# A change to a kernel

A Trainium2 kernel in raw Bass. Each change is traced through the code before it is run; then its result is given, and at the end why.

## The inputs

From the reference program:

~~~python
D_MODEL = 1024
BATCH = 1
SEQ = 256
DEPTH = 2
DEC_BATCH = 8
DEC_SEQ = 1
PAST_LEN = 2048
PAGE_SIZE = 128
N_EVEN = (DEPTH + 1) // 2
N_ODD = DEPTH // 2
SSD_HEAD_DIM = 64
SSD_HEADS = 16
D_SSD = SSD_HEADS * SSD_HEAD_DIM
SSD_GROUPS = 4
SSD_HEADS_PER_GROUP = SSD_HEADS // SSD_GROUPS
SSD_STATE = 128
SSD_CONV = 4
SSD_CHUNK = 128
SSD_CONV_DIM = D_SSD + 2 * SSD_GROUPS * SSD_STATE
DT_MIN = 0.001
DT_MAX = 0.1
GMLP_CHUNK = 128
GMLP_GROUPS = 8
D_GMLP = D_MODEL
GMLP_GROUP_DIM = D_GMLP // GMLP_GROUPS
IN_DIM = D_SSD + SSD_CONV_DIM + SSD_HEADS + 2 * D_GMLP
MIX_DIM = D_SSD + D_GMLP
D_CONF = D_MODEL
CONF_KERNEL = 31
D_FF = 2816
N_EXPERTS = 8
TOP_K = 2
RMS_EPS = 1e-6
LN_EPS = 1e-5
kernel_name = "hybrid_ssd_gmlp_conformer_moe_step"
~~~

The reference program's inputs, by name, type and shape:

~~~text
x_prompt: float32 [1, 256, 1024]
x_sample: float32 [8, 1, 1024]
state_ssm: float32 [1, 8, 16, 64, 128]
state_ssd_conv: float32 [1, 8, 3, 2048]
state_conf_conv: float32 [1, 8, 30, 1024]
norm_mix_even: float32 [1, 1024]
w_in_even: float32 [1, 1024, 5136]
ssd_conv_w: float32 [1, 4, 2048]
ssd_conv_b: float32 [1, 2048]
ssd_dt_bias: float32 [1, 16]
ssd_a_log: float32 [1, 16]
ssd_d: float32 [1, 16]
ssd_norm: float32 [1, 1024]
gmlp_ln_g: float32 [1, 1024]
gmlp_ln_b: float32 [1, 1024]
gmlp_w_s: float32 [1, 8, 128, 128]
gmlp_b_s: float32 [1, 8, 128]
w_out_even: float32 [1, 2048, 1024]
norm_ffn_even: float32 [1, 1024]
ffn_w_gate: float32 [1, 1024, 2816]
ffn_w_up: float32 [1, 1024, 2816]
ffn_w_down: float32 [1, 2816, 1024]
norm_mix_odd: float32 [1, 1024]
conf_w1: float32 [1, 1024, 2048]
conf_b1: float32 [1, 2048]
conf_dw_w: float32 [1, 31, 1024]
conf_dw_b: float32 [1, 1024]
conf_ln_g: float32 [1, 1024]
conf_ln_b: float32 [1, 1024]
conf_w2: float32 [1, 1024, 1024]
conf_b2: float32 [1, 1024]
norm_ffn_odd: float32 [1, 1024]
moe_router: float32 [1, 1024, 8]
moe_w_gate: float32 [1, 8, 1024, 2816]
moe_w_up: float32 [1, 8, 1024, 2816]
moe_w_down: float32 [1, 8, 2816, 1024]
final_norm: float32 [1024]
~~~

## The kernel

This version passes the check below. Parts that the changes do not touch are left out, as marked.

~~~python
from contextlib import ExitStack
import concourse.bass as bass
from concourse import mybir
F32 = mybir.dt.float32
I32 = mybir.dt.int32
ALU = mybir.AluOpType
ACT = mybir.ActivationFunctionType
AX = mybir.AxisListType
P = 128
D = 1024
DC = D // P
TP = 256
TS = 8
T = TP + TS
BLK = 3
ROWS = (P, P, TS)
XBC = 16
HEADS = 16
HD = 64
GR = 4
NST = 128
# ... lines 22 to 35 stand in the diff
NEG_BIG = -1e30
PARAMS = (("norm_mix_even", 8), ("ssd_conv_b", 16), ("ssd_norm", 8), ("gmlp_ln_g", 8), ("gmlp_ln_b", 8),
# ... lines 38 to 45 left out
def psum_tiles():
    out = []
    def add(name, *drained):
        out.append((name, drained))
# ... lines 50 to 120 left out
    add("lg", ("lg_ready", 2))
    for i in range(6):
# ... lines 123 to 128 stand in the diff
    RING = 7
    ctx = ExitStack()
    with ctx:
        def sb(name, cols, dt=F32, parts=P):
            return ctx.enter_context(nc.sbuf_tensor(name, [parts, cols], dt))
        sems = {}
        def sem(name):
            if name not in sems:
                sems[name] = ctx.enter_context(nc.semaphore(name))
            return sems[name]
# ... lines 139 to 141 left out
        ring = sb("ring", 4 * 6144)
# ... lines 143 to 146 left out
        ident = sb("ident", P)
        ones = sb("ones", P)
        upper = sb("upper", P)
        supper = sb("supper", P)
        negm = sb("negm", P)
# ... lines 152 to 158 stand in the diff
        bsrow = sb("bsrow", DC * P, parts=1)
        row16 = sb("row16", 16, parts=1)
        region = sb("region", 20800)
        def reg(at, n):
            return region[:, at:at + n]
# ... lines 164 to 216 left out
        CA0 = 7920
# ... lines 218 to 222 left out
        CC = reg(CA0 + 8240, DC * T).rearrange("p (c t) -> p c t", c=DC)
        crw = reg(CA0 + 10352, 1024)
        sgb = reg(CA0 + 11376, 2 * T).rearrange("p (s t) -> p s t", s=2)
        siluG = reg(CA0 + 11904, 2 * T).rearrange("p (s t) -> p s t", s=2)
# ... lines 227 to 241 stand in the diff
        m2 = rt[:, 72:96]
        mask = rt[:, 96:120]
        tmp24 = rt[:, 120:144]
        v12 = rt[:, 144:150]
# ... lines 246 to 264 stand in the diff
            return psum[NUM[name] % RING]
        def filled(eng, name):
            eng.wait_ge(sem("psum_full"), NUM[name] + 1)
# ... lines 268 to 272 left out
        NSM = len(small_steps)
        NBIG = len(big_steps)
        LAST_TILE = [("xbc", 4 * k + 3) for k in range(4)] + [(x, 4 * k + 3) for x in "vuz" for k in range(2)]
# ... lines 276 to 280 left out
        STEP = {}
# ... lines 282 to 287 left out
        SLOT_BASE = [arrived[f"w_slot{s}"] for s in range(4)]
        SLOT_USES = [len(range(s, LOADS, 4)) for s in range(4)]
        for s in range(4):
            sem(f"w_slot{s}")
# ... lines 292 to 298 left out
        bc = lambda ap, axis, shape: ap.unsqueeze(axis).broadcast_to(shape)
        block = ctx.enter_context(nc.Block())
        @block.sync
        def _(sp):
# ... lines 303 to 328 left out
            for s in small_steps + big_steps:
                n, slot, name, _ = STEP[s]
                dst = wview(s)
                if n == 0:
                    sp.wait_ge(sem("x_loaded"), 48)
# ... lines 334 to 336 left out
                elif n < NSM + 2:
                    sp.wait_ge(sem("fst_stored"), 16)
                    sp.wait_ge(sem("vrow_stored"), 16)
                    sp.wait_ge(sem("crow_stored"), 32)
# ... lines 341 to 361 left out
                for to, of in pieces:
                    sp.dma_start(to, of).then_inc(sem(name), 16)
# ... lines 364 to 366 left out
                if n == 2:
                    sp.dma_start(wrt[:, :].rearrange("p (c e) -> p c e", c=DC),
                                  i["moe_router"][0].rearrange("(c p) e -> p c e", p=P)).then_inc(sem("router_loaded"), 16)
                    sp.dma_start(bsrow[0:1, :], i["gmlp_b_s"].rearrange("a g t -> a (g t)")).then_inc(sem("bs_loaded"), 16)
                    sp.dma_start(o["ssd_conv_sample"][0, :, 0:2, :], i["state_ssd_conv"][0, :, 1:3, :]).then_inc(
# ... lines 372 to 403 stand in the diff
            order = [0]
            def then(ins):
                order[0] += 1
                ins.then_inc(sem("pool_step"), 1)
                pool.wait_ge(sem("pool_step"), order[0])
            then(g.memset(ident[:, :], 0.0))
            g.affine_select(out=ident[:, :], in_=ident[:, :], compare_op=ALU.not_equal, fill=1.0, base=0,
                            pattern=[[-1, P]], channel_multiplier=1).then_inc(sem("ident_ready"), 1)
            g.memset(ones[:, :], 1.0).then_inc(sem("ones_ready"), 1)
            then(g.memset(esel, 0.0))
            g.affine_select(out=esel.rearrange("h c (s m) -> h c s m", s=2),
                            in_=esel.rearrange("h c (s m) -> h c s m", s=2), compare_op=ALU.not_equal, fill=1.0,
                            base=0, pattern=[[-2, DC], [-1, 2], [0, HD]],
                            channel_multiplier=1).then_inc(sem("esel_ready"), 1)
            then(g.memset(bsel, 0.0))
            g.affine_select(out=bsel, in_=bsel, compare_op=ALU.not_equal, fill=1.0, base=0,
                            pattern=[[-1, TS], [0, P]], channel_multiplier=1).then_inc(sem("const_ready"), 1)
            then(g.memset(upper[:, :], 1.0))
            g.affine_select(out=upper[:, :], in_=upper[:, :], compare_op=ALU.is_ge, fill=0.0, base=0,
                            pattern=[[1, P]], channel_multiplier=-1).then_inc(sem("const_ready"), 1)
            then(g.memset(supper[:, :], 1.0))
            g.affine_select(out=supper[:, :], in_=supper[:, :], compare_op=ALU.is_gt, fill=0.0, base=0,
                            pattern=[[1, P]], channel_multiplier=-1).then_inc(sem("const_ready"), 1)
# ... lines 427 to 433 stand in the diff
                            pattern=[[0, DC], [-1, P]], channel_multiplier=1).then_inc(sem("wsn_ready"), 1)
# ... lines 435 to 443 left out
            def decay(b):
                pool.wait_ge(sem(f"st_loaded{b % 4}"), 16 * (b // 4 + 1))
                s = st[:, b % 4]
                g.tensor_tensor(s, s, bc(drv[:, :, 8 + b], 2, [P, DC, NST]), ALU.mult).then_inc(sem("st_decayed"), 1)
# ... lines 448 to 464 left out
            last.then_inc(sem("ctmp_ready"), 1)
            for n, c in enumerate(POOL_CHUNKS):
                pool.wait_ge(sem("ca_ready"), c + 1)
                dst = CC[:, c, 0:TP]
# ... lines 469 to 479 left out
            g.affine_select(out=ltm.rearrange("p (e j) -> p e j", e=EXP), in_=ltm.rearrange("p (e j) -> p e j", e=EXP),
                            compare_op=ALU.is_gt, fill=0.0, base=0, pattern=[[1, EXP], [-1, EXP]],
                            channel_multiplier=0).then_inc(sem("route_const"), 1)
# ... lines 483 to 488 stand in the diff
                pool.wait_ge(sem(f"st_stored{b}"), 32)
# ... lines 490 to 496 left out
        def _(act):
# ... lines 498 to 517 left out
            for k in range(2):
                filled(act, ("wsT", k))
                a.activation(wsT[:, 512 * k:512 * (k + 1)], tile(("wsT", k))[:, :], ACT.Copy).then_inc(
                    sem("wsT_ready"), 1)
            filled(act, "cbufT")
            a.activation(cbuf, tile("cbufT")[:, 0:384].rearrange("p (c k) -> p c k", c=XBC), ACT.Copy).then_inc(
                sem("cbuf_ready"), 1)
            for c in range(XBC + 2):
                if c < XBC:
                    filled(act, ("xbc", c))
                    a.activation(raw[:, c, 3:3 + T], tile(("xbc", c))[:, 0:T], ACT.Copy).then_inc(sem("raw_ready"), 1)
# ... lines 529 to 662 left out
            for k in range(2):
                filled(act, ("crw", k))
                a.activation(crw[0:38, 512 * k:512 * (k + 1)], tile(("crw", k))[0:38, :], ACT.Copy).then_inc(
# ... lines 666 to 688 left out
            for k in range(6):
                filled(act, ("xt2", k))
                n = ROWS[k // 2]
                a.activation(acc[0:n, k // 2, 512 * (k % 2):512 * (k % 2) + 512], tile(("xt2", k))[0:n, :],
                             ACT.Copy).then_inc(sem("acc_ready"), 1)
            for k in range(6):
# ... lines 695 to 697 left out
                n = ROWS[k // 2]
                a.activation(htok[0:n, k // 2, 512 * (k % 2):512 * (k % 2) + 512], tile(("ht", k))[0:n, :],
# ... lines 700 to 728 stand in the diff
                a.activation(ssum[0:n, k:k + 1], ssum[0:n, k:k + 1], ACT.Sqrt, scale=1.0 / D,
                             bias=eps[0:n, 0:1]).then_inc(sem("fin_root"), 1)
            yp = o["y_prompt"][0].rearrange("(k p) d -> p k d", p=P)
            for k in range(BLK):
                act.wait_ge(sem("out_ready"), k + 1)
                dst = yp[:, k] if k < 2 else o["y_sample"].rearrange("b s d -> (b s) d")
                act.dma_start(dst, acc[0:ROWS[k], k, :]).then_inc(sem("y_stored"), 16)
        @block.vector
        def _(dve):
            v = nc.vector
            order = [0]
            def then(ins):
                order[0] += 1
                ins.then_inc(sem("dve_step"), 1)
                dve.wait_ge(sem("dve_step"), order[0])
            def after(ins):
                order[0] += 1
                ins.then_inc(sem("dve_step"), 1)
            def reach():
                dve.wait_ge(sem("dve_step"), order[0])
# ... lines 749 to 761 left out
            for k in range(6):
# ... lines 763 to 765 left out
                v.tensor_copy(XT[:, 4 * (k % 2):4 * (k % 2) + 4, P * (k // 2):P * (k // 2) + n], src).then_inc(
# ... lines 767 to 1000 left out
                v.tensor_tensor(CC[:, c, :], CC[:, c, :], rstd[:, :], ALU.mult).then_inc(sem("cc_norm"), 1)
# ... lines 1002 to 1012 stand in the diff
            filled(dve, "lg")
# ... lines 1014 to 1016 left out
            dve.wait_ge(sem("route_const"), 2)
# ... lines 1018 to 1039 left out
            v.tensor_tensor(v12[:, 0:3], v12[:, 0:3], v12[:, 3:6], ALU.subtract).then_inc(sem("gate_diff"), 1)
# ... lines 1041 to 1049 left out
            after(v.tensor_copy(cnt, tile("pos")[:, 24:32]))
            v.tensor_scalar(posm, tile("pos")[:, 0:24], 1000.0, None, ALU.add).then_inc(sem("pos_ready"), 1)
# ... lines 1052 to 1119 stand in the diff
                dve.wait_ge(sem("fin_root"), k + 1)
                r = ssum[0:n, k:k + 1]
# ... lines 1122 to 1125 left out
        def _(pe):
            mm, tr = nc.tensor.matmul, nc.tensor.transpose
            turn = [0]
            def claim(name):
# ... lines 1130 to 1132 left out
                if n >= RING:
                    for s, value in TILES[n - RING][1]:
                        pe.wait_ge(sem(s), value)
# ... lines 1136 to 1138 left out
            def weights(step):
                _, _, name, value = STEP[step]
                pe.wait_ge(sem(name), value)
# ... lines 1142 to 1149 left out
            def stat(name, ready, first, SQ, c, n=DC):
# ... lines 1151 to 1153 left out
                pe.wait_ge(sem(ready), first + c + 1)
# ... lines 1155 to 1205 left out
            for k in range(4):
                ps = claim(("crow", k))
                for j in range(4):
                    ins = tr(ps[0:11, P * j:P * (j + 1)], raw[:, 4 * k + j, T - 8:T + 3], ident[:, :])
                done(ins)
            def sample_bc(k):
# ... lines 1212 to 1218 stand in the diff
                w = weights(("in", 4112 + 512 * s)).rearrange("p (c n) -> p c n", c=DC)
                for j in range(4):
# ... lines 1221 to 1457 left out
            for k in range(BLK):
                mm(ps[:, 8 * k:8 * k + 8], supper[:, :], mask[:, 8 * k:8 * k + 8], start=True, stop=k == 0)
                for b in range(k):
                    mm(ps[:, 8 * k:8 * k + 8], ones[:, :], mask[:, 8 * b:8 * b + 8], start=False, stop=b == k - 1)
            for b in range(BLK):
# ... lines 1463 to 1538 stand in the diff
        'gmlp_w_s', 'gmlp_b_s', 'w_out_even', 'norm_ffn_even', 'ffn_w_gate', 'ffn_w_up', 'ffn_w_down',
# ... lines 1540 to 1551 left out
    arrays, ins, outs = {}, {}, {}
# ... lines 1553 to 1555 left out
        ins[name] = nc.dram_tensor(f"in_{name}_dram", a.shape, _mybir.dt.from_np(a.dtype), kind="ExternalInput").ap()
# ... lines 1557 to 1561 left out
~~~

## The check

Each version is built for the chip and then run in the instruction-level simulator with its race detector on. The run must end, and the outputs must be finite and agree with the reference within bounds. A version can fail by a data race, a semaphore race, a deadlock, NaN or inf, wrong values, a read of memory that it has not written, or a refusal by the build. The simulator fills memory that was never written with NaN and refuses most reads of bytes that still belong to an earlier tile. The race detector takes semaphore waits and drains, with what follows from them, as order. Queue order serves between TensorE's matmuls and transposes, except in the row-tile case below; on another engine it does not order a compute instruction's write after an earlier compute instruction's read, whatever the distance. It also counts as data races, when nothing orders them, two engines on one PSUM bank and 32-partition quadrant, reads included; two matmuls from different row tiles of one tiling mode into one bank and quadrant; and two Pool instructions in which different Q7 cores both read or both write the same 16 partitions, the cores being counted from each operand's start partition. A wait on an engine's compute instruction covers its earlier compute instructions. Most reads of SBUF or PSUM bytes last written under another tensor's name are refused, padding included.

## Change 1, to the kernel above

~~~diff
--- before.py
+++ after.py
@@ -22,14 +22,23 @@
 FF = 2816
 FC = FF // P
 EXP = 8
-CAP = 112
-ROUNDS = 3
+SEQ_RANK = (0, 4, 1, 5, 2, 3, 6, 7)
+SEQ_CAP = (128, 64, 128, 64, 128, 128, 64, 64)
+STATIC = 7
+XROUNDS = 4
+PIECES = 24
+MSLOT = 3072
+QCH = 352
+QALL = 4 * QCH
+DBLK = ((0, 2), (2, 5), (5, 8), (8, 11))
+GATE_DONE = (2, 6, 12, 16)
+UP_DONE = (4, 8, 14, 18)
 KC = 31
 POOL_CHUNKS = (0,)
 PE_CHUNKS = (3, 6)
 DVE_CHUNKS = (1, 2, 4, 5, 7)
 DIAGS = 40
-ITEMS = EXP * ROUNDS
+ITEMS = 1 + EXP * XROUNDS
 LOADS = FF // 256
 RMS_EPS = 1e-6
 LN_EPS = 1e-5
@@ -123,6 +132,34 @@
         add(("ht", i), ("htok_ready", i + 1))
     add("pos", ("pos_ready", 1))
     return out
+def bank_uses():
+    at = [1, 1]
+    out = []
+    for s in range(EXP + 1):
+        cap = SEQ_CAP[min(s, EXP - 1)]
+        def use(*banks):
+            got = tuple(at[b - 4] if b in banks else None for b in (4, 5))
+            for b in banks:
+                at[b - 4] += 1
+            return got
+        item = {"start": tuple(at)}
+        if s:
+            item["selT"] = use(4)
+        item["T0"] = use(4) if cap == 64 else use(4, 5)
+        if s:
+            item["scat"] = use(4, 5)
+            use(4, 5)
+            use(4, 5)
+        item["T1"] = use(5) if cap == 64 else use(4, 5)
+        item["T2"] = use(4) if cap == 64 else use(4, 5)
+        item["gather"] = use(4, 5)
+        item["T3"] = use(5) if cap == 64 else use(4, 5)
+        out.append(item)
+    return out
+USES = bank_uses()
+STEP4 = USES[EXP]["start"][0] - USES[EXP - 1]["start"][0]
+STEP5 = USES[EXP]["start"][1] - USES[EXP - 1]["start"][1]
+MULS = [sum(4 * SEQ_CAP[k] // 64 for k in range(s)) for s in range(EXP + 1)]
 def build(nc, i, o):
     TILES = psum_tiles()
     NUM = {name: n for n, (name, _) in enumerate(TILES)}
@@ -152,7 +189,8 @@
         bselt = sb("bselt", TS * P, parts=TS)
         bsel = bselt[0:TS, :].rearrange("k (b m) -> k b m", b=TS)
         par = sb("par", 512)
-        iota = sb("iota", CAP)
+        iota = sb("iota", P)
+        iota64 = sb("iota64", P)
         rstd = sb("rstd", T)
         muS = sb("muS", T)
         eps = sb("eps", 2)
@@ -227,15 +265,19 @@
         ctail = reg(CA0 + 12432, 64)
         ptmp = siluG.rearrange("p s t -> p (s t)")[:, 0:2 * TP].rearrange("p (s t) -> p s t", s=2)
         htok = reg(0, 3072).rearrange("p (k d) -> p k d", k=BLK)
-        acc = reg(CA0, 3072).rearrange("p (k d) -> p k d", k=BLK)
-        ysb = reg(CA0 + 3072, 1024)
-        xg = reg(CA0 + 4096, DC * CAP).rearrange("p (c j) -> p c j", c=DC)
-        Sel = reg(CA0 + 4992, BLK * CAP).rearrange("p (k j) -> p k j", k=BLK)
-        SelG = reg(CA0 + 5328, BLK * CAP).rearrange("p (k j) -> p k j", k=BLK)
-        SelGT = reg(CA0 + 5664, BLK * P)
-        hact = reg(CA0 + 6048, 4 * CAP).rearrange("p (s f j) -> p s f j", s=2, f=2)
-        sgm = reg(CA0 + 6496, 4 * CAP).rearrange("p (s f j) -> p s f j", s=2, f=2)
-        rt = reg(CA0 + 6944, 1152)
+        act_sb = reg(3072, 2 * QALL).rearrange("p (r q) -> p r q", r=2)
+        fsq = reg(3072, 1024)
+        hTt = reg(5888, 2816)
+        hT128 = hTt.rearrange("p (b r j) -> p b r j", r=2, j=P)
+        hT64 = hTt[:, 0:1408].rearrange("p (b r j) -> p b r j", r=2, j=64)
+        acc = reg(8704, 3072).rearrange("p (k d) -> p k d", k=BLK)
+        ysb = reg(11776, 1024)
+        xg = reg(12800, 1024).rearrange("p (c j) -> p c j", c=DC)
+        Sel = reg(13824, BLK * P).rearrange("p (k j) -> p k j", k=BLK)
+        SelG = reg(14208, BLK * P).rearrange("p (k j) -> p k j", k=BLK)
+        SelGT = reg(14592, BLK * P)
+        sgm = reg(14976, 2 * QCH).rearrange("p (s j) -> p s j", s=2)
+        rt = reg(15680, 1408)
         L = rt[:, 0:24]
         rank = rt[:, 24:48]
         m1 = rt[:, 48:72]
@@ -246,19 +288,29 @@
         gt12 = rt[:, 150:162]
         valid = rt[:, 162:165]
         cnt = rt[:, 165:173]
-        nrf = rt[:, 173:176]
+        nrf = rt[:, 173:179]
         cmp1 = rt[:, 192:384]
         cmp2 = rt[:, 384:576]
         ltm = rt[:, 576:640]
         posm = rt[:, 640:664]
         gate = rt[:, 664:688]
-        NT = ITEMS + 2
+        NT = EXP + EXP * XROUNDS + 1
         ptab = rt[:, 700:700 + 3 * NT].rearrange("p (k n) -> p k n", k=BLK)
-        gtab = rt[:, 800:800 + 3 * NT].rearrange("p (k n) -> p k n", k=BLK)
-        ssum = rt[:, 900:903]
-        fgain = reg(CA0 + 8096, 1024)
-        fsq = reg(3072, 1024)
-        tint = sb("tint", 2, I32, parts=1)
+        gtab = rt[:, 830:830 + 3 * NT].rearrange("p (k n) -> p k n", k=BLK)
+        ssum = rt[:, 960:963]
+        eidx = rt[:, 964:972]
+        seqr = rt[:, 972:980]
+        capv = rt[:, 980:988]
+        key = rt[:, 988:996]
+        rank8 = rt[:, 996:1004]
+        ordf = rt[:, 1004:1012]
+        over = rt[:, 1012:1020]
+        pm = rt[:, 1020:1044]
+        gm = rt[:, 1044:1068]
+        perm = rt[:, 1072:1136]
+        pt1 = rt[:, 1136:1328]
+        fgain = reg(17088, 1024)
+        tint = sb("tint", 10, I32, parts=1)
         psum = [ctx.enter_context(nc.psum_tensor(f"ps{b}", [P, 512], F32)) for b in range(8)]
         STAT = psum[7]
         def tile(name):
@@ -372,32 +424,49 @@
                         sem("moved"), 16)
                     sp.dma_start(o["conf_conv_sample"][0, :, 0:29, :], i["state_conf_conv"][0, :, 1:30, :]).then_inc(
                         sem("moved"), 16)
-            def expert(e, t, first=False):
-                g = i["moe_w_gate"][0, bass.ds(e, 1)].rearrange("a (c p) n -> p (a c) n", p=P)
-                u = i["moe_w_up"][0, bass.ds(e, 1)].rearrange("a (c p) n -> p (a c) n", p=P)
-                d = i["moe_w_down"][0, bass.ds(e, 1)].rearrange("a (f p) n -> p (a f) n", p=P)
-                for k in range(LOADS):
-                    slot = k % 4
-                    last = k - 4 if k >= 4 else ((LOADS - 1 - k) // 4 * 4 + k) - LOADS
-                    if first and last < 0:
-                        filled(sp, LAST_TILE[last])
-                    else:
-                        sp.wait_ge(sem("w_used"), t * LOADS + (last + 1))
-                    dst = ring[:, 6144 * slot:6144 * (slot + 1)]
-                    for j, (to, of) in enumerate((
-                            (dst[:, 0:2048].rearrange("p (c n) -> p c n", c=DC), g[:, :, 256 * k:256 * (k + 1)]),
-                            (dst[:, 2048:4096].rearrange("p (c n) -> p c n", c=DC), u[:, :, 256 * k:256 * (k + 1)]),
-                            (dst[:, 4096:6144].rearrange("p (f n) -> p f n", f=2), d[:, 2 * k:2 * k + 2, :]))):
-                        sp.dma_start(to, of).then_inc(sem(f"w_slot{slot}"), 16)
-            expert(0, 0, first=True)
-            with sp.Fori(1, EXP) as e:
-                expert(e, e)
+            def expert(e, seq, begun=True):
+                g = i["moe_w_gate"][0, bass.ds(e, 1)].rearrange("a (c p) (r q) -> p (a c) r q", p=P, r=2)
+                u = i["moe_w_up"][0, bass.ds(e, 1)].rearrange("a (c p) (r q) -> p (a c) r q", p=P, r=2)
+                d = i["moe_w_down"][0, bass.ds(e, 1)].rearrange("a (b p) n -> p (a b) n", p=P)
+                def load_up(n, k):
+                    for m, w in ((0, g), (1, u)):
+                        for j in range(2):
+                            at = n + 2 * m + j
+                            slot = at % 8
+                            if begun or at >= 8:
+                                sp.wait_ge(sem("w_used"), seq * PIECES + (at - 7))
+                            dst = ring[:, MSLOT * slot:MSLOT * slot + 2816].rearrange("p (c r q) -> p c r q", c=4, r=2)
+                            for r in range(2):
+                                sp.dma_start(dst[:, :, r, :], w[:, 4 * j:4 * j + 4, r, QCH * k:QCH * (k + 1)]).then_inc(
+                                    sem(f"mw{slot}"), 16)
+                def load_down(n, k):
+                    b0, b1 = DBLK[k]
+                    for r in range(2):
+                        slot = (n + r) % 8
+                        if begun or n + r >= 8:
+                            sp.wait_ge(sem("w_used"), seq * PIECES + (n + r - 7))
+                        dst = ring[:, MSLOT * slot:MSLOT * slot + 1024 * (b1 - b0)].rearrange("p (b n) -> p b n", b=b1 - b0)
+                        sp.dma_start(dst, d[:, 11 * r + b0:11 * r + b1, :]).then_inc(sem(f"mw{slot}"), 32)
+                load_up(0, 0)
+                load_up(4, 1)
+                load_down(8, 0)
+                load_up(10, 2)
+                load_up(14, 3)
+                load_down(18, 1)
+                load_down(20, 2)
+                load_down(22, 3)
+            sp.wait_ge(sem("ord_ready"), 1)
+            def chosen(s):
+                return sp.value_load(tint[0:1, s], min_val=0, max_val=EXP - 1)
+            expert(chosen(slice(2, 3)), 0, False)
+            with sp.Fori(1, EXP) as s:
+                expert(chosen(bass.ds(s + 2, 1)), s)
             sp.wait_ge(sem("rounds_ready"), 1)
-            rounds = sp.value_load(tint[0:1, 1:2], min_val=1, max_val=ROUNDS)
+            rounds = sp.value_load(tint[0:1, 1:2], min_val=1, max_val=XROUNDS + 1)
             with sp.If(rounds > 1):
                 with sp.Fori(1, rounds) as r:
-                    with sp.Fori(0, EXP) as e:
-                        expert(e, r * EXP + e)
+                    with sp.Fori(0, EXP) as s:
+                        expert(chosen(bass.ds(s + 2, 1)), r * EXP + s)
         @block.gpsimd
         def _(pool):
             g = nc.gpsimd
@@ -427,7 +496,9 @@
             then(g.memset(negm[:, :], 0.0))
             g.affine_select(out=negm[:, :], in_=negm[:, :], compare_op=ALU.is_ge, fill=NEG_BIG, base=0,
                             pattern=[[1, P]], channel_multiplier=-1).then_inc(sem("const_ready"), 1)
-            g.iota(iota[:, :], pattern=[[1, CAP]], base=0, channel_multiplier=0,
+            g.iota(iota[:, :], pattern=[[1, P]], base=0, channel_multiplier=0,
+                   allow_small_or_imprecise_dtypes=True).then_inc(sem("const_ready"), 1)
+            g.iota(iota64[:, :], pattern=[[0, 2], [1, P // 2]], base=0, channel_multiplier=0,
                    allow_small_or_imprecise_dtypes=True).then_inc(sem("const_ready"), 1)
             pool.wait_ge(sem("ws_loaded"), 16)
             g.affine_select(out=wsn, in_=wsn, compare_op=ALU.is_ge, fill=0.0, base=0,
@@ -483,6 +554,11 @@
             then(g.memset(valid, 1.0))
             g.affine_select(out=valid[:, 2:3], in_=valid[:, 2:3], compare_op=ALU.is_gt, fill=0.0, base=TS,
                             pattern=[[0, 1]], channel_multiplier=-1).then_inc(sem("route_const"), 1)
+            g.iota(eidx, pattern=[[1, EXP]], base=0, channel_multiplier=0,
+                   allow_small_or_imprecise_dtypes=True).then_inc(sem("route_const"), 1)
+            for s in range(EXP):
+                g.memset(seqr[:, s:s + 1], float(SEQ_RANK[s])).then_inc(sem("route_const"), 1)
+                g.memset(capv[:, s:s + 1], float(SEQ_CAP[s])).then_inc(sem("route_const"), 1)
             pool.dma_start(fgain[:, :], i["final_norm"].rearrange("(a n) -> a n", a=1).broadcast_to([P, D])).then_inc(
                 sem("fgain_loaded"), 16)
             for b in range(4):
@@ -700,29 +776,64 @@
                              ACT.Copy).then_inc(sem("htok_ready"), 1)
             act.wait_ge(sem("gate_diff"), 1)
             a.activation(gt12[:, 0:3], v12[:, 0:3], ACT.Exp).then_inc(sem("gate_exp"), 1)
+            def moe_xg(cap, n4):
+                act.wait_ge(sem("t_full4"), n4 + 1)
+                a.activation(xg[:, 0:4, 0:cap], psum[4][:, 0:4 * cap].rearrange("p (c j) -> p c j", c=4),
+                             ACT.Copy).then_inc(sem("t_free4"), 1)
+            def moe_item(s, t):
+                cap = SEQ_CAP[s]
+                reps = cap // 64
+                used = PIECES * s + t * PIECES
+                def silu(k):
+                    act.wait_ge(sem("w_used"), used + GATE_DONE[k])
+                    for r in range(reps):
+                        n = MULS[s] + reps * k + r
+                        if n >= 2:
+                            act.wait_ge(sem("moe_mul"), t * 4 + (n - 1))
+                        a.activation(sgm[:, n % 2], psum[r if reps == 2 else k % 2][:, 0:QCH], ACT.Silu).then_inc(
+                            sem("moe_silu"), 1)
+                def columns(k):
+                    b0, b1 = DBLK[k]
+                    n4, n5 = USES[s][f"T{k}"]
+                    nb = b1 - b0
+                    if n4 is not None:
+                        act.wait_ge(sem("t_full4"), t * STEP4 + (n4 + 1))
+                        src = psum[4][:, 0:P * nb]
+                        if cap == P:
+                            a.activation(hT128[:, b0:b1, 0, :], src.rearrange("p (b j) -> p b j", b=nb), ACT.Copy).then_inc(
+                                sem("t_free4"), 1)
+                        else:
+                            a.activation(hTt[:, P * b0:P * b1], src, ACT.Copy).then_inc(sem("t_free4"), 1)
+                    if n5 is not None:
+                        act.wait_ge(sem("t_full5"), t * STEP5 + (n5 + 1))
+                        src = psum[5][:, 0:P * nb]
+                        if cap == P:
+                            a.activation(hT128[:, b0:b1, 1, :], src.rearrange("p (b j) -> p b j", b=nb), ACT.Copy).then_inc(
+                                sem("t_free5"), 1)
+                        else:
+                            a.activation(hTt[:, P * b0:P * b1], src, ACT.Copy).then_inc(sem("t_free5"), 1)
+                silu(0)
+                silu(1)
+                columns(0)
+                silu(2)
+                columns(1)
+                silu(3)
+                columns(2)
+                moe_xg(SEQ_CAP[min(s + 1, EXP - 1)], t * STEP4 + USES[s]["gather"][0])
+                columns(3)
+                act.wait_ge(sem("w_used"), used + PIECES)
+                a.activation(ysb[0:cap, 0:512], psum[6][0:cap, :], ACT.Copy).then_inc(sem("ysb_lo"), 1)
+            moe_xg(SEQ_CAP[0], 0)
+            for s in range(STATIC):
+                moe_item(s, 0)
             act.wait_ge(sem("rounds_ready"), 1)
-            items = act.value_load(tint[0:1, 0:1], min_val=EXP, max_val=ITEMS)
-            act.wait_ge(sem("gathered"), 1)
-            a.activation(xg[:, 0:4], psum[4][:, 0:4 * CAP].rearrange("p (c j) -> p c j", c=4),
-                         ACT.Copy).then_inc(sem("xg_lo"), 1)
+            items = act.value_load(tint[0:1, 0:1], min_val=1, max_val=ITEMS)
             with act.Fori(0, items) as t:
-                for k in range(LOADS):
-                    act.wait_ge(sem("gu_full"), t * LOADS + (k + 1))
-                    act.wait_ge(sem("moe_act"), t * LOADS + max(k, 1))
-                    a.activation(sgm[:, k % 2], psum[k % 2][:, 0:2 * CAP].rearrange("p (f j) -> p f j", f=2),
-                                 ACT.Silu).then_inc(sem("moe_silu"), 1)
-                act.wait_ge(sem("gathered"), t + 2)
-                a.activation(xg[:, 0:4], psum[4][:, 0:4 * CAP].rearrange("p (c j) -> p c j", c=4),
-                             ACT.Copy).then_inc(sem("xg_lo"), 1)
-                act.wait_ge(sem("w_used"), t * LOADS + LOADS)
-                act.wait_ge(sem("scatter_full"), (t + 1) * 6)
-                a.activation(ysb[0:CAP, 0:512], psum[2][0:CAP, :], ACT.Copy).then_inc(sem("ysb_lo"), 1)
+                moe_item(STATIC, t)
             for k in range(BLK):
                 n = ROWS[k]
-                if k == 0:
-                    act.wait_ge(sem("moe_scatter"), items * 6 + 7)
-                else:
-                    act.wait_ge(sem("fin_sq"), k)
+                act.wait_ge(sem("t_free4"), items * STEP4 + (USES[EXP]["selT"][0] - STEP4 + k + 2))
+                act.wait_ge(sem("t_free5"), items * STEP5 + (USES[EXP]["scat"][1] - STEP5 + k + 1))
                 a.activation(fsq[0:n, :], acc[0:n, k, :], ACT.Square, accum_out=ssum[0:n, k:k + 1]).then_inc(
                     sem("fin_sq"), 1)
                 act.wait_ge(sem("fin_sq"), k + 1)
@@ -1002,11 +1113,7 @@
             residual(2, "w2", "conf_b2")
             norm(3, "norm_ffn_odd")
             after(v.memset(htok[:, 2, :], 0.0))
-            v.memset(SelGT[:, :], 0.0).then_inc(sem("moe_scatter"), 1)
-            v.memset(hact[:, :, :, :].rearrange("p s f j -> p (s f j)"), 0.0).then_inc(sem("moe_act"), 1)
-            v.memset(ysb[:, 0:512], 0.0).then_inc(sem("ysb_lo"), 1)
-            v.memset(ysb[:, 512:1024], 0.0).then_inc(sem("ysb_hi"), 1)
-            after(v.memset(rt[:, 700:900], -1000.0))
+            after(v.memset(rt[:, 700:953], -1000.0))
             then(v.memset(L, 0.0))
             v.memset(gtab.rearrange("p k n -> p (k n)"), 0.0).then_inc(sem("moe_zero"), 1)
             dve.wait_ge(sem("moe_zero"), 1)
@@ -1052,68 +1159,107 @@
             reach()
             dve.wait_ge(sem("pos_ready"), 1)
             then(v.tensor_tensor(posm, posm, mask, ALU.mult))
-            for r in range(ROUNDS):
-                after(v.tensor_scalar(ptab[:, :, 1 + EXP * r:1 + EXP * (r + 1)], k8(posm), -1000.0 - CAP * r, None,
-                                      ALU.add))
-                after(v.tensor_copy(gtab[:, :, 1 + EXP * r:1 + EXP * (r + 1)], k8(gate)))
-            then(v.tensor_reduce(nrf[:, 0:1], cnt, AX.X, ALU.max))
-            after(v.tensor_scalar(nrf[:, 1:2], nrf[:, 0:1], float(CAP), None, ALU.is_gt))
-            then(v.tensor_scalar(nrf[:, 2:3], nrf[:, 0:1], float(2 * CAP), 1.0, ALU.is_gt, ALU.add))
-            then(v.tensor_tensor(nrf[:, 0:1], nrf[:, 1:2], nrf[:, 2:3], ALU.add))
-            after(v.tensor_scalar(tint[0:1, 0:1], nrf[0:1, 0:1], float(EXP), None, ALU.mult))
+            k8a = lambda ap: bc(ap, 1, [P, EXP, EXP])
+            k8b = lambda ap: bc(ap, 2, [P, EXP, EXP])
+            ej = lambda ap: ap.rearrange("p (e j) -> p e j", e=EXP)
+            dve.wait_ge(sem("route_const"), 3 + 2 * EXP)
+            then(v.scalar_tensor_tensor(out=key, in0=cnt, scalar=8.0, in1=eidx, op0=ALU.mult, op1=ALU.subtract))
+            then(v.tensor_tensor(ej(pt1[:, 0:64]), k8a(key), k8b(key), ALU.is_gt))
+            then(v.tensor_reduce(rank8, ej(pt1[:, 0:64]), AX.X, ALU.add))
+            then(v.tensor_tensor(ej(perm), k8a(rank8), k8b(seqr), ALU.is_equal))
+            then(v.tensor_tensor(ej(pt1[:, 0:64]), ej(perm), k8a(eidx), ALU.mult))
+            then(v.tensor_reduce(ordf, ej(pt1[:, 0:64]), AX.X, ALU.add))
+            v.tensor_copy(tint[0:1, 2:10], ordf[0:1, :]).then_inc(sem("ord_ready"), 1)
+            pk = pt1.rearrange("p (k e j) -> p k e j", k=BLK, e=EXP)
+            for k in range(BLK):
+                after(v.tensor_tensor(pk[:, k], ej(perm), k8a(posm[:, 8 * k:8 * k + 8]), ALU.mult))
             reach()
-            v.tensor_copy(tint[0:1, 1:2], nrf[0:1, 0:1]).then_inc(sem("rounds_ready"), 1)
+            then(v.tensor_reduce(pm, pt1.rearrange("p (m j) -> p m j", j=EXP), AX.X, ALU.add))
+            then(v.tensor_scalar(ptab[:, :, 0:EXP], k8(pm), -1000.0, None, ALU.add))
+            def select(cap, at):
+                for b in range(BLK):
+                    ins = v.tensor_scalar(Sel[:, b, 0:cap], iota[:, 0:cap], ptab[:, b, at], None, ALU.is_equal)
+                ins.then_inc(sem("sel_ready"), 1)
+            select(SEQ_CAP[0], slice(0, 1))
+            for k in range(BLK):
+                after(v.tensor_tensor(pk[:, k], ej(perm), k8a(gate[:, 8 * k:8 * k + 8]), ALU.mult))
             reach()
-            def select(t):
+            then(v.tensor_reduce(gm, pt1.rearrange("p (m j) -> p m j", j=EXP), AX.X, ALU.add))
+            for r in range(XROUNDS + 1):
+                after(v.tensor_copy(gtab[:, :, EXP * r:EXP * (r + 1)], k8(gm)))
+            for r in range(XROUNDS):
+                after(v.scalar_tensor_tensor(out=ptab[:, :, EXP * (r + 1):EXP * (r + 2)], in0=k8(pm),
+                                             scalar=-1000.0 - 64.0 * r, in1=bc(capv, 1, [P, BLK, EXP]), op0=ALU.add,
+                                             op1=ALU.subtract))
+            then(v.tensor_tensor(ej(pt1[:, 0:64]), ej(perm), k8a(cnt), ALU.mult))
+            then(v.tensor_reduce(over, ej(pt1[:, 0:64]), AX.X, ALU.add))
+            then(v.tensor_tensor(over, over, capv, ALU.subtract))
+            then(v.tensor_reduce(nrf[:, 0:1], over, AX.X, ALU.max))
+            for r in range(XROUNDS):
+                after(v.tensor_scalar(nrf[:, 1 + r:2 + r], nrf[:, 0:1], 64.0 * r, None, ALU.is_gt))
+            reach()
+            then(v.tensor_reduce(nrf[:, 5:6], nrf[:, 1:1 + XROUNDS], AX.X, ALU.add))
+            after(v.tensor_scalar(tint[0:1, 0:1], nrf[0:1, 5:6], float(EXP), 1.0, ALU.mult, ALU.add))
+            reach()
+            v.tensor_scalar(tint[0:1, 1:2], nrf[0:1, 5:6], 1.0, None, ALU.add).then_inc(sem("rounds_ready"), 1)
+            reach()
+            def moe_xg(cap, n5):
+                dve.wait_ge(sem("t_full5"), n5 + 1)
+                v.tensor_copy(xg[:, 4:8, 0:cap], psum[5][:, 0:4 * cap].rearrange("p (c j) -> p c j", c=4)).then_inc(
+                    sem("t_free5"), 1)
+            def gates_turned(n4):
+                dve.wait_ge(sem("t_full4"), n4 + 1)
+                v.tensor_copy(SelGT[:, :], psum[4][:, 0:BLK * P]).then_inc(sem("t_free4"), 1)
+            def scattered(n4, n5):
+                for k in range(BLK):
+                    n = ROWS[k]
+                    lo, hi = acc[0:n, k, 0:512], acc[0:n, k, 512:1024]
+                    dve.wait_ge(sem("t_full4"), n4 + (k + 1))
+                    v.tensor_tensor(lo, lo, psum[4][0:n, :], ALU.add).then_inc(sem("t_free4"), 1)
+                    dve.wait_ge(sem("t_full5"), n5 + (k + 1))
+                    v.tensor_tensor(hi, hi, psum[5][0:n, :], ALU.add).then_inc(sem("t_free5"), 1)
+            def moe_item(s, t):
+                cap = SEQ_CAP[s]
+                reps = cap // 64
+                used = PIECES * s + t * PIECES
+                def multiply(k):
+                    dve.wait_ge(sem("w_used"), used + UP_DONE[k])
+                    for r in range(reps):
+                        n = MULS[s] + reps * k + r
+                        dve.wait_ge(sem("moe_silu"), t * 4 + (n + 1))
+                        v.tensor_tensor(act_sb[:, r, QCH * k:QCH * (k + 1)], sgm[:, n % 2],
+                                        psum[2 + (r if reps == 2 else k % 2)][:, 0:QCH], ALU.mult).then_inc(
+                            sem("moe_mul"), 1)
+                multiply(0)
+                if s:
+                    gates_turned(t * STEP4 + USES[s]["selT"][0])
                 for b in range(BLK):
-                    ins = v.tensor_scalar(Sel[:, b, :], iota[:, :], ptab[:, b, bass.ds(t + 1, 1)], None, ALU.is_equal)
-                ins.then_inc(sem("sel_ready"), 1)
-            def gather_out():
-                v.tensor_copy(xg[:, 4:8], psum[5][:, 0:4 * CAP].rearrange("p (c j) -> p c j", c=4)).then_inc(
-                    sem("xg_hi"), 1)
-            def select_gates(t):
-                for b in range(BLK):
-                    ins = v.tensor_scalar(SelG[:, b, :], iota[:, :], ptab[:, b, bass.ds(t, 1)],
-                                          gtab[:, b, bass.ds(t, 1)], ALU.is_equal, ALU.mult)
+                    own = slice(s, s + 1) if s < STATIC else bass.ds(t + STATIC, 1)
+                    ins = v.tensor_scalar(SelG[:, b, :], (iota if cap == P else iota64)[:, :], ptab[:, b, own],
+                                          gtab[:, b, own], ALU.is_equal, ALU.mult)
                 ins.then_inc(sem("selg_ready"), 1)
-            def scatter(t):
-                dve.wait_ge(sem("selgT_full"), t + 1)
-                v.tensor_copy(SelGT[0:CAP, :], psum[4][0:CAP, 0:BLK * P]).then_inc(sem("selgT_ready"), 1)
-                for k in range(6):
-                    n = ROWS[k // 2]
-                    dve.wait_ge(sem("scatter_full"), t * 6 + (k + 1))
-                    dst = acc[0:n, k // 2, 512 * (k % 2):512 * (k % 2) + 512]
-                    v.tensor_tensor(dst, dst, psum[5 + k % 2][0:n, :], ALU.add).then_inc(sem("moe_scatter"), 1)
-            items = dve.value_load(tint[0:1, 0:1], min_val=EXP, max_val=ITEMS)
+                select(SEQ_CAP[min(s + 1, EXP - 1)], slice(s + 1, s + 2) if s < STATIC else bass.ds(t + EXP, 1))
+                multiply(1)
+                if s:
+                    scattered(t * STEP4 + USES[s]["scat"][0], t * STEP5 + USES[s]["scat"][1])
+                multiply(2)
+                multiply(3)
+                moe_xg(SEQ_CAP[min(s + 1, EXP - 1)], t * STEP5 + USES[s]["gather"][1])
+                dve.wait_ge(sem("w_used"), used + PIECES)
+                if cap == P:
+                    ins = v.tensor_copy(ysb[:, 512:1024], psum[7][:, :])
+                else:
+                    ins = v.tensor_copy(ysb[64:128, 0:512], psum[6][64:128, :])
+                ins.then_inc(sem("ysb_hi"), 1)
             dve.wait_ge(sem("acc_ready"), 6)
-            select(0)
-            dve.wait_ge(sem("gathered"), 1)
-            gather_out()
+            moe_xg(SEQ_CAP[0], 0)
+            for s in range(STATIC):
+                moe_item(s, 0)
+            items = dve.value_load(tint[0:1, 0:1], min_val=1, max_val=ITEMS)
             with dve.Fori(0, items) as t:
-                for k in range(LOADS):
-                    if k == 0:
-                        select_gates(t)
-                    dve.wait_ge(sem("moe_silu"), t * LOADS + (k + 1))
-                    if k >= 2:
-                        dve.wait_ge(sem("w_used"), t * LOADS + (k - 1))
-                    v.tensor_tensor(hact[:, k % 2], sgm[:, k % 2],
-                                    psum[k % 2][:, 2 * CAP:4 * CAP].rearrange("p (f j) -> p f j", f=2),
-                                    ALU.mult).then_inc(sem("moe_act"), 1)
-                    if k == 3:
-                        dve.wait_ge(sem("moe_scatter"), t * 6 + 1)
-                        scatter(t)
-                    if k == 7:
-                        dve.wait_ge(sem("gathered"), t + 1)
-                        select(t + 1)
-                dve.wait_ge(sem("gathered"), t + 2)
-                gather_out()
-                dve.wait_ge(sem("w_used"), t * LOADS + LOADS)
-                dve.wait_ge(sem("scatter_full"), (t + 1) * 6)
-                v.tensor_copy(ysb[0:CAP, 512:1024], psum[3][0:CAP, :]).then_inc(sem("ysb_hi"), 1)
-            select_gates(items)
-            dve.wait_ge(sem("moe_scatter"), items * 6 + 1)
-            scatter(items)
-            dve.wait_ge(sem("moe_scatter"), items * 6 + 7)
+                moe_item(STATIC, t)
+            gates_turned(items * STEP4 + (USES[EXP]["selT"][0] - STEP4))
+            scattered(items * STEP4 + (USES[EXP]["selT"][0] - STEP4 + 1), items * STEP5 + (USES[EXP]["scat"][1] - STEP5))
             dve.wait_ge(sem("fgain_loaded"), 16)
             for k in range(BLK):
                 n = ROWS[k]
@@ -1212,7 +1358,7 @@
                 for b in range(2):
                     if k == 0 and b == 0:
                         pe.wait_ge(sem("sbc_ready"), 2)
-                        pe.wait_ge(sem("const_ready"), 5)
+                        pe.wait_ge(sem("const_ready"), 6)
                     ps = claim(("BC", 2 * k + b))
                     done(mm(ps[:, :], bsel[:, k, :], sBC[:, 512 * b:512 * (b + 1)], start=True, stop=True))
             for s in range(2):
@@ -1463,76 +1609,125 @@
                 ins = mm(ps[:, 24:32], ones[:, :], mask[:, 8 * b:8 * b + 8], start=b == 0, stop=b == BLK - 1)
             done(ins)
             assert turn[0] == len(TILES)
-            def gather(value):
+            def gather(cap, value, n4, n5):
                 pe.wait_ge(sem("sel_ready"), value)
-                for c in range(DC):
-                    for b in range(BLK):
-                        ins = mm(psum[4 + c // 4][:, CAP * (c % 4):CAP * (c % 4 + 1)], htok[:, b, P * c:P * (c + 1)],
-                                 Sel[:, b, :], start=b == 0, stop=b == BLK - 1)
-                ins.then_inc(sem("gathered"), 1)
-            def scatter(t):
-                pe.wait_ge(sem("selg_ready"), t + 1)
-                pe.wait_ge(sem("xg_lo"), t + 1)
+                for half, n in enumerate((n4, n5)):
+                    if not isinstance(n, int) or n:
+                        pe.wait_ge(sem(f"t_free{4 + half}"), n)
+                    for c in range(4):
+                        d = 4 * half + c
+                        for b in range(BLK):
+                            ins = mm(psum[4 + half][:, cap * c:cap * (c + 1)], htok[:, b, P * d:P * (d + 1)],
+                                     Sel[:, b, 0:cap], start=b == 0, stop=b == BLK - 1)
+                    ins.then_inc(sem(f"t_full{4 + half}"), 1)
+            def turn_gates(value, n4):
+                pe.wait_ge(sem("selg_ready"), value)
+                pe.wait_ge(sem("t_free4"), n4)
                 for b in range(BLK):
-                    ins = tr(psum[4][0:CAP, P * b:P * (b + 1)], SelG[:, b, :], ident[:, :])
-                ins.then_inc(sem("selgT_full"), 1)
-            def scatter_rows(t):
-                pe.wait_ge(sem("selgT_ready"), t + 1)
-                pe.wait_ge(sem("ysb_lo"), t + 1)
-                pe.wait_ge(sem("ysb_hi"), t + 1)
-                pe.wait_ge(sem("xg_hi"), t + 1)
-                for k in range(6):
-                    b, n = k // 2, ROWS[k // 2]
-                    if k >= 2:
-                        pe.wait_ge(sem("moe_scatter"), t * 6 + k)
-                    mm(psum[5 + k % 2][0:n, :], SelGT[0:CAP, P * b:P * b + n],
-                       ysb[0:CAP, 512 * (k % 2):512 * (k % 2) + 512], start=True, stop=True).then_inc(
-                        sem("scatter_full"), 1)
-            def up(t, k):
-                w = ring[:, 6144 * (k % 4):6144 * (k % 4 + 1)]
-                pe.wait_ge(sem(f"w_slot{k % 4}"), t * (48 * SLOT_USES[k % 4]) + (SLOT_BASE[k % 4] + 48 * (k // 4 + 1)))
-                pe.wait_ge(sem("moe_act"), t * LOADS + max(k, 1))
-                for m in range(2):
-                    wm = w[:, 2048 * m:2048 * (m + 1)].rearrange("p (c n) -> p c n", c=DC)
-                    for f in range(2):
-                        at = CAP * (2 * m + f)
-                        for c in range(DC):
-                            ins = mm(psum[k % 2][:, at:at + CAP], wm[:, c, P * f:P * (f + 1)], xg[:, c, :],
-                                     start=c == 0, stop=c == DC - 1)
-                ins.then_inc(sem("gu_full"), 1)
-            def down(t, k):
-                w = ring[:, 6144 * (k % 4) + 4096:6144 * (k % 4 + 1)].rearrange("p (f n) -> p f n", f=2)
-                pe.wait_ge(sem("moe_act"), t * LOADS + (k + 2))
-                if k == 0:
-                    pe.wait_ge(sem("ysb_lo"), t + 1)
-                    pe.wait_ge(sem("ysb_hi"), t + 1)
-                for f in range(2):
-                    for h in range(2):
-                        ins = mm(psum[2 + h][0:CAP, :], hact[:, k % 2, f, :], w[:, f, 512 * h:512 * (h + 1)],
-                                 start=k == 0 and f == 0, stop=k == LOADS - 1 and f == 1)
-                ins.then_inc(sem("w_used"), 1)
+                    ins = tr(psum[4][:, P * b:P * (b + 1)], SelG[:, b, :], ident[:, :])
+                ins.then_inc(sem("t_full4"), 1)
+            def scatter(cap, value, selT, n4, n5):
+                pe.wait_ge(sem("ysb_lo"), value)
+                pe.wait_ge(sem("ysb_hi"), value)
+                pe.wait_ge(sem("t_free4"), selT + 1)
+                for b in range(BLK):
+                    n = ROWS[b]
+                    for h, at in enumerate((n4, n5)):
+                        pe.wait_ge(sem(f"t_free{4 + h}"), at + b)
+                        if cap == P:
+                            ins = mm(psum[4 + h][0:n, :], SelGT[:, P * b:P * b + n], ysb[:, 512 * h:512 * (h + 1)],
+                                     start=True, stop=True)
+                        else:
+                            ins = mm(psum[4 + h][0:n, :], SelGT[64 * h:64 * h + 64, P * b:P * b + n],
+                                     ysb[64 * h:64 * h + 64, 0:512], start=True, stop=True)
+                        ins.then_inc(sem(f"t_full{4 + h}"), 1)
+            def moe_item(s, t):
+                cap = SEQ_CAP[s]
+                reps = cap // 64
+                first = MULS[s]
+                def piece(n):
+                    slot = n % 8
+                    pe.wait_ge(sem(f"mw{slot}"), t * 96 + 32 * (3 * s + n // 8 + 1))
+                    return ring[:, MSLOT * slot:MSLOT * (slot + 1)]
+                def up(k, n):
+                    count = first + reps * k if reps == 2 else first + max(k - 1, 0)
+                    for m in range(2):
+                        if count:
+                            pe.wait_ge(sem(("moe_silu", "moe_mul")[m]), t * 4 + count)
+                        for j in range(2):
+                            w = piece(n + 2 * m + j)[:, 0:2816].rearrange("p (c r q) -> p c r q", c=4, r=2)
+                            for c in range(4):
+                                for r in range(2):
+                                    if cap == P:
+                                        out = psum[2 * m + r][:, 0:QCH]
+                                    else:
+                                        out = psum[2 * m + k % 2][64 * r:64 * r + 64, 0:QCH]
+                                    ins = mm(out, xg[:, 4 * j + c, 0:cap], w[:, c, r, :], start=j + c == 0,
+                                             stop=j + c == 4)
+                            ins.then_inc(sem("w_used"), 1)
+                def turn_act(k):
+                    b0, b1 = DBLK[k]
+                    pe.wait_ge(sem("moe_mul"), t * 4 + (first + reps * (k + 1)))
+                    for bank, at, step in ((4, USES[s][f"T{k}"][0], STEP4), (5, USES[s][f"T{k}"][1], STEP5)):
+                        if at is None:
+                            continue
+                        pe.wait_ge(sem(f"t_free{bank}"), t * step + at)
+                        for b in range(b0, b1):
+                            ins = tr(psum[bank][:, P * (b - b0):P * (b - b0 + 1)],
+                                     act_sb[:, bank - 4 if cap == P else 0, P * b:P * (b + 1)], ident[:, :])
+                        ins.then_inc(sem(f"t_full{bank}"), 1)
+                def down(k, n):
+                    b0, b1 = DBLK[k]
+                    for bank, at, step in ((4, USES[s][f"T{k}"][0], STEP4), (5, USES[s][f"T{k}"][1], STEP5)):
+                        if at is not None:
+                            pe.wait_ge(sem(f"t_free{bank}"), t * step + (at + 1))
+                    if k == 0 and s:
+                        pe.wait_ge(sem("ysb_lo"), t + s)
+                        pe.wait_ge(sem("ysb_hi"), t + s)
+                    for r in range(2):
+                        w = piece(n + r)[:, 0:1024 * (b1 - b0)].rearrange("p (b n) -> p b n", b=b1 - b0)
+                        for b in range(b0, b1):
+                            for h in range(2):
+                                if cap == P:
+                                    out, lhsT = psum[6 + h][:, :], hT128[:, b, r, :]
+                                else:
+                                    out, lhsT = psum[6][64 * h:64 * h + 64, :], hT64[:, b, r, :]
+                                ins = mm(out, lhsT, w[:, b - b0, 512 * h:512 * (h + 1)], start=b + r == 0,
+                                         stop=b + r == 11)
+                        ins.then_inc(sem("w_used"), 1)
+                pe.wait_ge(sem("t_free4"), t * STEP4 + ((USES[s - 1]["gather"][0] if s else 0) + 1))
+                pe.wait_ge(sem("t_free5"), t * STEP5 + ((USES[s - 1]["gather"][1] if s else 0) + 1))
+                up(0, 0)
+                if s:
+                    turn_gates(t + s, t * STEP4 + USES[s]["selT"][0])
+                up(1, 4)
+                turn_act(0)
+                if s:
+                    scatter(SEQ_CAP[s - 1], t + s, t * STEP4 + USES[s]["selT"][0], t * STEP4 + USES[s]["scat"][0],
+                            t * STEP5 + USES[s]["scat"][1])
+                down(0, 8)
+                up(2, 10)
+                turn_act(1)
+                up(3, 14)
+                turn_act(2)
+                down(1, 18)
+                gather(SEQ_CAP[min(s + 1, EXP - 1)], t + (s + 2), t * STEP4 + USES[s]["gather"][0],
+                       t * STEP5 + USES[s]["gather"][1])
+                turn_act(3)
+                down(2, 20)
+                down(3, 22)
             for s, value in [x for _, dr in TILES[-RING:] for x in dr]:
                 pe.wait_ge(sem(s), value)
+            gather(SEQ_CAP[0], 1, 0, 0)
+            for s in range(STATIC):
+                moe_item(s, 0)
             pe.wait_ge(sem("rounds_ready"), 1)
-            items = pe.value_load(tint[0:1, 0:1], min_val=EXP, max_val=ITEMS)
-            gather(1)
+            items = pe.value_load(tint[0:1, 0:1], min_val=1, max_val=ITEMS)
             with pe.Fori(0, items) as t:
-                pe.wait_ge(sem("xg_lo"), t + 1)
-                pe.wait_ge(sem("xg_hi"), t + 1)
-                for k in range(LOADS):
-                    up(t, k)
-                    if k >= 1:
-                        down(t, k - 1)
-                    if k == 2:
-                        scatter(t)
-                    if k == 4:
-                        scatter_rows(t)
-                    if k == 8:
-                        pe.wait_ge(sem("moe_scatter"), t * 6 + 7)
-                        gather(t + 2)
-                down(t, LOADS - 1)
-            scatter(items)
-            scatter_rows(items)
+                moe_item(STATIC, t)
+            after = items * STEP4 + (USES[EXP]["selT"][0] - STEP4)
+            turn_gates(items + STATIC, after)
+            scatter(SEQ_CAP[STATIC], items + STATIC, after, after + 1, items * STEP5 + (USES[EXP]["scat"][1] - STEP5))
 STATS = ("norm0", "lnv_mean", "lnv_var", "norm1", "norm2", "lnc_mean", "lnc_var", "norm3")
 _INS = ['x_prompt', 'x_sample', 'state_ssm', 'state_ssd_conv', 'state_conf_conv', 'norm_mix_even', 'w_in_even',
         'ssd_conv_w', 'ssd_conv_b', 'ssd_dt_bias', 'ssd_a_log', 'ssd_d', 'ssd_norm', 'gmlp_ln_g', 'gmlp_ln_b',
~~~

### Trace

1. The hunks in order.
 - Constants: `SEQ_RANK`, `SEQ_CAP`, `PIECES=24`, `MSLOT=3072`, `QCH=352`, `ITEMS=33`.
 - `bank_uses()` numbers the uses of PSUM banks 4 and 5.
 - `iota` widens to 128; `iota64` is new.
 - The region map moves: `act_sb`, `hTt`, `acc`, `ysb`, `xg`, `Sel`, `SelG`, `SelGT`, `sgm`, `rt`, `fgain`. `tint` grows to 10.
 - SP: pieces into 8 ring slots, semaphores `mw0..7`, `w_used`, `ord_ready`.
 - Pool: `iota64`, `eidx`, `seqr`, `capv`.
 - ACT: `silu`, `columns`, `moe_xg`. DVE: sort, selects, multiply, scatter add.
 - PE: `const_ready` 6, then the new MoE items with `t_full4/5` and `t_free4/5`.

2. Region map. `htok` 0–3072, `act_sb` 3072–5888 (2·1408), `hTt` to 8704, `acc` to 11776, `ysb` to 12800, `xg` to 13824, `Sel` to 14208, `SelG` to 14592, `SelGT` to 14976, `sgm` to 15680, `rt` to 17088, `fgain` 17088–18112, inside 20800. `fsq` shares only `act_sb`. In `rt`: `ptab` 700–823, `gtab` 830–953, `ssum` 960–963, `eidx` to `over` 964–1020, `pm`, `gm` to 1068, `perm` 1072–1136, `pt1` to 1328. No overlap.

3. Do the early Pool writes to `rt` hit live `CC`? `CC` is 16160–18272, so `ltm` (16256) and `eidx` (16644) lie in it. The old `fgain` at 16016–17040 also overlapped `CC`, and its DMA follows the `ltm` select with no wait between. Its guard therefore stands in left-out lines at or above 479. Whether that guard precedes the `ltm` memset, and who last used 4096–7920, is left out too. It stays a residual risk.

4. Sort. `key = 8*cnt - eidx` is distinct per expert; `rank8` counts the greater keys; `perm[s,e]` is rank equal to `seqr[s]`; `ordf` is the expert of place s. Each RAW goes through `then` or `reach`. `route_const` is 2 + 1 + 16 = 19 = `3 + 2 * EXP`. `iota64` is Pool's, earlier than those increments, so that wait covers it. `const_ready` now totals 6, as PE waits.

5. Overflow. Round r shifts by `capv + 64 r`: four rounds of 64 over a cap of at least 64 reach 320, above 264 tokens. `tint[0]` = 8n+1 ≤ 33 and `tint[1]` = n+1 ≤ 5. The loop's last `select` reads column `t + 8` = 40, the last of 41, holding -1000; `gtab` is filled to 40. SP loads 8 + 8n sequences; the engines run 7 + 8n + 1. Equal.

6. Ring. Piece `at` uses slot `at % 8` and waits `seq*24 + at - 7`, the consumption of piece at−8. Every piece adds 32 to `mw`: two DMAs of 16, or one of 32. PE waits `t*96 + 32*(3*s + n//8 + 1)`; piece 23 of s=0 waits 96, piece 0 of s=7, t=1 waits 96+704=800 = 32·25. The Trainium skill allows larger multiples of 16, and only the full count is used. Sequence 0 does not wait for its first eight slots: `ord_ready` follows `cnt` from the `pos` tile, whose matmuls come after all earlier ring readers on PE. Closed.

7. `w_used` in PE order: up0 2, 4; up1 6, 8; down0 10; up2 12, 14; up3 16, 18; down1 20; then 24. `GATE_DONE` and `UP_DONE` agree.

8. Shapes. Gate and up split F as r·1408+q, and down reads blocks `11*r+b`: the same f. Chunks end at 352, 704, 1056, 1408, covering blocks up to 2, 5, 8, 11. For cap 64, rows 64r of `act_sb` hold half r; the transpose puts it at columns 128b+64r+j, which is `hT64`. Start and stop: `j+c` is 0 once and 4 once; `b+r` is 0 once and 11 once. A second start in the same bank at partition 64 touches other quadrants, so the zero-region rule leaves the first group alone.

9. Banks 4 and 5. PE order is selT, T0, three scatters, T1, T2, gather, T3, the order of `bank_uses`. Use n waits `t_free >= n`, fills to n+1, and its reader raises `t_free` to n+1. ACT and DVE both increment `t_free4`; can two increments compete? Each fill waits for the preceding release, so they form one chain. `STEP4` is 1+1+3+1+1 = 7 and `STEP5` is 3+1+1+1 = 6. Items 6 and 7 both have cap 64, so `USES[6]["gather"]` plus one step equals item 7's. The tail skips T0, hence `after + 1`; DVE and ACT use the same offset, and ACT's `k + 2` is the release of scatter k.

10. Banks 0–3. With reps 2, `up` waits for all earlier silus and multiplies. With reps 1 it alternates banks and waits `first + k - 1`, chunk k−2. `sgm[n % 2]` is overwritten after multiply n−2; t·4 keeps the parity.

11. Banks 6 and 7. `down(0)` waits for both `ysb` counts of the prior item. For cap 64, ACT reads partitions 0–63 and DVE 64–127 of bank 6: different quadrants. Scatter with K=64 uses row tile 0 for bank 4 and row tile 64 for bank 5, never the same bank, and earlier bank contents are drained first.

12. SBUF reuse. `act_sb` chunk 0 is rewritten after `w_used + 4` of the next item, later than all its transposes. `hTt` is rewritten after the next T0, later than all down matmuls. `Sel` is rewritten after the prior gather's `t_full5`; `SelG` after its transposes; `SelGT` after a later PE fill. `ysb` is rewritten at `used + 24`, after the scatter; the change of owner of rows 64–127 is ordered because PE waited on both counts. The `acc` adds of successive items are same-engine RAW on DVE; `t_full` there implies PE saw the previous `t_free`, which closes it. The final ops wait `fin_root`, behind the last releases.

13. Deadlock: PE T0 needs multiply(1), DVE's after gates, which PE filled earlier. Scatter needs columns(0), which ACT runs after silu(1). T2 needs silu(3), which follows columns(1), filled by T1 before. T3 needs both `moe_xg`, each reached. The chain advances.

14. Build points: `iota64` has a two-level pattern on a flat output of 128, and `value_load` takes a register index. Both counts agree (2·64 = 128); the Trainium skill does not say more. Growth in SBUF is about 600 bytes per partition.

15. Forecast: no printed line yields a fault. The riskiest new access is the two-engine release of banks 4 and 5, closed by `pe.wait_ge(sem(f"t_free{bank}"), t * step + at)`. What remains is the overlay on left-out tenants of the region and the build's view of step 14. A pass is expected.

Verdict before the run: it passes the check (chance of passing: 71 in 100).

### Result

The version passed the check.

## Why change 1 passed

A near version failed with a data race:

~~~text
PsumBankConflict: PSUM bank conflict (core 0): Activation READ(ps6) and the earlier DVE READ(ps6) both use PSUM bank 6, partitions 0-31, and nothing orders them: the earlier instruction is DVE instruction #647 and engine Activation is only synchronized with DVE instructions through #646.
Prior Instruction I-4844 : DVE TensorCopy wait:S[w_used]>=48 out=[dt.float32@region_set+12032:[[20800, 128], [1, 256]]] in=[dt.float32@ps6_set+256:[[512, 128], [1, 256]]]  update:S[ysb_hi]++1
[cut]
~~~

From that version to this one (the hunks that bear on the fault; 3 others are left out):

~~~diff
--- before.py
+++ after.py
@@ -821,6 +823,5 @@
                 columns(3)
                 act.wait_ge(sem("w_used"), used + PIECES)
-                width = 512 if cap == P else 256
-                a.activation(ysb[:, 0:width], psum[6][:, 0:width], ACT.Copy).then_inc(sem("ysb_lo"), 1)
+                a.activation(ysb[0:cap, 0:512], psum[6][0:cap, :], ACT.Copy).then_inc(sem("ysb_lo"), 1)
             moe_xg(SEQ_CAP[0], 0)
             for s in range(STATIC):
@@ -1249,5 +1250,5 @@
                     ins = v.tensor_copy(ysb[:, 512:1024], psum[7][:, :])
                 else:
-                    ins = v.tensor_copy(ysb[:, 256:512], psum[6][:, 256:512])
+                    ins = v.tensor_copy(ysb[64:128, 0:512], psum[6][64:128, :])
                 ins.then_inc(sem("ysb_hi"), 1)
             dve.wait_ge(sem("acc_ready"), 6)
~~~

The change's cap-64 items leave both output halves in `psum[6]`, and ACT and DVE drain that bank after the same wait, `used + PIECES`, with no order between them. The check counts two engines on one PSUM bank and 32-partition quadrant as a race, reads included; the PSUM page of the Trainium skill states the same rule.

The passing version splits by partitions: the down matmuls write `psum[6][64 * h:64 * h + 64, :]`, ACT reads `psum[6][0:cap, :]` with cap 64, and DVE reads `psum[6][64:128, :]`. The engines stay in different quadrants. For cap 128, ACT has bank 6 and DVE bank 7.

The near version split by columns: ACT `psum[6][:, 0:width]` with width 256, DVE `psum[6][:, 256:512]`. Both cover all quadrants. The message shows this pair: `ps6_set+256` copied to `region_set+12032`, which is `ysb` at 11776 plus 256, after `w_used` 48 = 24·1 + 24. That is item 1, the first with cap 64. Disjoint columns do not help.

Across items, PE waits for both `ysb_lo` and `ysb_hi` before `down(0)` refills the bank.

On a chip. No chip run of this version is shown, and a pass in the simulator leaves that open.

The trace in hindsight. Step 11 decided it, naming the exact split that the near version lacked.

False steps. Step 13: "PE T0 needs multiply(1)"; `turn_act(0)` waits `first + reps`, so multiply(0). "T2 needs silu(3)"; it waits `first + reps * 3`, so multiply(2) and silu(2). "T3 needs both `moe_xg`" holds only for cap 128; with cap 64, T3 uses bank 5 alone, released by DVE. The absence of a deadlock survives. Step 3: "with no wait between"; `then(g.memset(valid, 1.0))` waits on `pool_step`, though only for Pool itself.

Step 3's guards rested on left-out lines; the run settles that doubt and step 14's build doubt, for the simulator and the build only.

To carry over. When two engines drain one PSUM bank without an order between them, check that their partitions lie in different 32-partition quadrants; separate columns of the bank do not suffice, even for two reads.
